# A change to a kernel

A Trainium2 kernel in raw Bass. Each change is traced through the code before it is run; then its result is given, and at the end why.

## The inputs

From the reference program:

~~~python
D_MODEL = 1024
BATCH = 1
SEQ = 128
DEPTH = 2
DEC_BATCH = 1
DEC_SEQ = 512
PAST_LEN = 128
GRID_W = 64
ROPE_THETA = 10000.0
NORM_EPS = 1e-6
Q_BLOCK = 128
NEG_INF = -1e30
DIFF_HEADS = 4
DIFF_QK_DIM = 64
DIFF_V_DIM = 2 * DIFF_QK_DIM
MLA_HEADS = 8
MLA_Q_RANK = 384
MLA_KV_RANK = 256
MLA_NOPE_DIM = 64
MLA_ROPE_DIM = 32
MLA_V_DIM = 64
AB_IN_SIZES = (DIFF_HEADS * 2 * DIFF_QK_DIM, DIFF_HEADS * 2 * DIFF_QK_DIM, DIFF_HEADS * DIFF_V_DIM,
               MLA_Q_RANK, MLA_KV_RANK, MLA_ROPE_DIM)
AB_IN = sum(AB_IN_SIZES)
AB_OUT = DIFF_HEADS * DIFF_V_DIM + MLA_HEADS * MLA_V_DIM
SWA_HEADS = 16
SWA_KV_HEADS = 4
SWA_GROUP = SWA_HEADS // SWA_KV_HEADS
SWA_HEAD_DIM = 64
WINDOW = 128
SWA_OUT = SWA_HEADS * SWA_HEAD_DIM
SWA_IN = SWA_OUT + 2 * SWA_KV_HEADS * SWA_HEAD_DIM
N_EXPERTS = 16
N_GROUPS = 4
EXPERTS_PER_GROUP = N_EXPERTS // N_GROUPS
TOP_K = 2
D_EXPERT = 256
N_AB_LAYERS = (DEPTH + 1) // 2
N_SWA_LAYERS = DEPTH // 2
F32 = jnp.float32
~~~

The reference program's inputs, by name, type and shape:

~~~text
x_prompt: float32 [1, 128, 1024]
x_sample: float32 [1, 512, 1024]
cache_diff_k: float32 [1, 1, 128, 4, 2, 64]
cache_diff_v: float32 [1, 1, 128, 4, 128]
cache_mla_ckv: float32 [1, 1, 128, 256]
cache_mla_krope: float32 [1, 1, 128, 32]
cache_swa_k: float32 [1, 1, 128, 4, 64]
cache_swa_v: float32 [1, 1, 128, 4, 64]
c: float32 [1, 1024]
c_ctx: float32 [1024]
ada_w: float32 [2, 1024, 6144]
ada_b: float32 [2, 6144]
norm1_g: float32 [2, 1024]
norm2_g: float32 [2, 1024]
final_norm_g: float32 [1024]
ab_w_in: float32 [1, 1024, 2208]
diff_lambda: float32 [1, 4, 64]
diff_subln_g: float32 [1, 128]
mla_q_norm_g: float32 [1, 384]
mla_w_qb: float32 [1, 384, 768]
mla_kv_norm_g: float32 [1, 256]
mla_w_kvb: float32 [1, 256, 1024]
ab_w_out: float32 [1, 1024, 1024]
swa_w_in: float32 [1, 1024, 1536]
swa_sink: float32 [1, 16]
swa_w_out: float32 [1, 1024, 1024]
router_w: float32 [1024, 16]
router_bias: float32 [16]
moe_w_gate: float32 [2, 16, 1024, 256]
moe_w_up: float32 [2, 16, 1024, 256]
moe_w_down: float32 [2, 16, 256, 1024]
~~~

## The kernel

This version passes the check below. Parts that the changes do not touch are left out, as marked.

~~~python
import math
from contextlib import ExitStack
import numpy as np
import concourse.bass as bass
from concourse import mybir
F32 = mybir.dt.float32
I32 = mybir.dt.int32
ALU = mybir.AluOpType
ACT = mybir.ActivationFunctionType
AX_X = mybir.AxisListType.X
P = 128
D = 1024
KC = D // P
MT = 5
PROMPT = 4
KT = 6
CACHE_KT, PROMPT_KT = 4, 5
# ... lines 18 to 21 left out
E, F = 16, 256
NG, EPG = 4, 4
NT = (MT * P * 2 + E * (P - 1)) // P
EPS = 1e-6
NEG = -1e30
# ... lines 27 to 32 stand in the diff
    c = np.zeros((P, NCONST), np.float32)
    i = np.arange(P)
    c[:, C_ID:C_ID + P] = np.eye(P)
    c[:, C_TRI:C_TRI + P] = i[:, None] < i[None, :]
    c[:, C_ONE:C_ONE + P] = 1.0
# ... lines 38 to 59 left out
def attention_units(l):
    heads = [("diff", h) for h in range(8)] + [("mla", h) for h in range(8)] if l == 0 else \
        [("swa", h) for h in range(16)]
    units = []
    for p in range(len(heads) // 2):
        for m in range(MT):
            for kind, h in heads[2 * p:2 * p + 2]:
                if m == PROMPT:
                    kts = [PROMPT_KT]
                elif kind == "swa":
                    kts = [t for t in (m - 1, m, m + 1) if 0 <= t < 4] + [CACHE_KT]
                else:
# ... lines 72 to 81 stand in the diff
    return out
def build(nc, x_prompt, x_sample, cache_diff_k, cache_diff_v, cache_mla_ckv, cache_mla_krope, cache_swa_k,
          cache_swa_v, c_s, c_ctx, ada_w, ada_b, norm1_g, norm2_g, final_norm_g, ab_w_in, diff_lambda,
          diff_subln_g, mla_q_norm_g, mla_w_qb, mla_kv_norm_g, mla_w_kvb, ab_w_out, swa_w_in, swa_sink,
          swa_w_out, router_w, router_bias, moe_w_gate, moe_w_up, moe_w_down, consts,
          y_prompt, y_sample, new_diff_k, new_diff_v, new_mla_ckv, new_mla_krope, new_swa_k, new_swa_v):
    with ExitStack() as ctx:
        def sb(name, shape, dt=F32):
            return ctx.enter_context(nc.sbuf_tensor(name, shape, dt))
# ... lines 91 to 94 left out
        def scratch(name, shape, dt=F32):
            return nc.dram_tensor(name, shape, dt, kind="Internal").ap()
        class Repeated:
            def __init__(self, name, total):
                self.sem, self.total = sem(name), total
            def at(self, l, n):
                return l * self.total + n
        ps = ctx.enter_context(nc.psum_tensor("ps", [P, 8, 512], F32))
        X = sb("x_rows", [P, MT * D])
# ... lines 104 to 110 stand in the diff
            v = region[:, at:at + int(np.prod(dims))]
            names = "abcd"[:len(dims)]
            if len(dims) > 1:
                v = v.rearrange(f"p ({' '.join(names)}) -> p {' '.join(names)}", **dict(zip(names[1:], dims[1:])))
            return v
        ident = cst[:, C_ID:C_ID + P]
# ... lines 117 to 122 left out
        w_in = view(A, 0, KC, AB_IN)
        qaT = view(A, KC * AB_IN, 4, MT * P)
        qbT = view(A, 0, MH, MT * P)
        kbT = view(A, 20 * KB, MH, NKEY)
        vb = view(A, 44 * KB, KT, 512)
        w_swa = view(A, 0, KC, SWA_IN)
        w_swao = view(A, 48 * KB, KC, D)
        ada_ring = [[view(R, i * 16 * KB, KC, 512) for i in range(3)] for R in (B, A)]
# ... lines 131 to 144 left out
        radd = [view(ST, i * P, P) for i in range(2)]
        rmul = [view(ST, (2 + i) * P, P) for i in range(2)]
        arow = [view(ST, (4 + i) * P, P) for i in range(2)]
        acol = [view(ST, (6 + i) * P, 96) for i in range(2)]
        ada_out = [[view(A, KC * AB_IN + i * 512, 512) for i in range(2)], [view(ST, 8 * KB + i * 512, 512) for i in range(2)]]
        junk = view(ST, 4 * KB, D)
        qrow = view(ST, 0, 512)
        krow = view(ST, 2 * KB, 512)
        rtmp = view(ST, 4 * KB, 512)
        rtmp2 = view(ST, 6 * KB, 512)
        qlrow = view(ST, 8 * KB, QL)
        cvrow = view(ST, 8 * KB + QL, CKV + KR)
# ... lines 157 to 165 stand in the diff
        xg = [[view(A, at * KB + i * D, D) for i in range(2)] for at in (72, 16)]
        xgT = [[view(A, at * KB + i * D, KC, P) for i in range(2)] for at in (48, 24)]
        yr = [view(H, i * D, D) for i in range(2)]
        aT = [view(H, 8 * KB + i * 2 * P, 2 * P) for i in range(2)]
        ebuf = [view(H, 10 * KB + i * 2 * P, 2 * P) for i in range(2)]
# ... lines 171 to 188 left out
        cache_k = sb("cache_k_rows", [P, 512])
        cache_c = view(ST, 8 * KB + QL + CKV + KR, CKV + KR)
        sqj = sb("square_out", [P, 384])
        ckv_g = sb("ckv_g", [P, CKV])
        ada_cols = [sb(f"ada_cols{l}", [P, 96]) for l in range(2)]
        cin = sb("cond_in", [P, 2, KC])
        cex = sb("cond_exp", [P, 2, KC])
        csil = sb("cond_silu", [P, 2, KC])
        gcols = sb("gain_cols", [P, 4])
        rw = sb("router_w_sb", [P, KC, E])
        rbias = sb("router_bias_sb", [P, E])
        sink8 = sb("sink8", [P, 16])
        lam = sb("lam", [P, 8])
        ss = sb("sum_squares", [P, 16])
        var = sb("variance", [P, 16])
        rstd = sb("rstd", [P, 16])
        mhalf = sb("minus_half", [P, 16])
        nmx = sb("neg_max", [P, 4])
        mxs = sb("row_max", [P, 4])
        rsum = sb("row_sum", [P, 4])
        rrec = sb("row_rec", [P, 4])
        orow = sb("head_rows", [P, 2, P])
        osq = sb("head_squares", [P, P])
        scores = sb("scores", [P, MT, E])
        wsel = sb("wsel", [P, 4, MT])
        slots = sb("slots", [P, 2, MT], I32)
        eidf = sb("eid_f", [P, NT])
        eidi = sb("eid_i", [P, NT], I32)
        idall = sb("slot_ids", [P, NT], I32)
        idt = [sb(f"slot_ids_now{i}", [P, 1], I32) for i in range(2)]
        ada_rows = scratch("ada_rows", [2, 2, 6 * D])
        h2_dram = scratch("h2_rows", [MT * P, D])
        y_dram = scratch("expert_rows", [NT * P, D])
        ld_cst, ld_c, ld_x, ld_x2, ld_small, ld_mod = (sem(n) for n in ("ld_cst", "ld_c", "ld_x", "ld_x2", "ld_small", "ld_mod"))
        ld_ada = [sem(f"ld_ada{i}") for i in range(3)]
        ld_win, ld_lat, ld_cache, ld_vcache = (sem(n) for n in ("ld_win", "ld_lat", "ld_cache", "ld_vcache"))
# ... lines 225 to 231 stand in the diff
        def wide(l, n):
            return sum(len(units[l][b[0]][3]) == 5 for b in blocks[l][:n])
        def due(l, i, what):
            return [(n, b[0]) for n, b in enumerate(blocks[l]) if b[what] == i]
        ld_wout = Repeated("ld_wout", 16)
        ld_gate = Repeated("ld_gate", 32)
# ... lines 238 to 246 left out
        s_s = Repeated("s_scores", UNITS)
        s_nm = Repeated("s_negmax", UNITS)
        s_p = Repeated("s_probs", UNITS)
        s_cmb = sem("s_combined")
        s_t = Repeated("s_probsT", len(blocks[0]))
        s_ta = Repeated("s_pTa", len(blocks[0]))
        s_td = Repeated("s_pTd", wide(0, len(blocks[0])))
        s_o = Repeated("s_pv", len(blocks[0]))
        s_oe = Repeated("s_oevac", len(blocks[0]))
# ... lines 256 to 258 left out
        s_x = Repeated("s_mixT", UNITS // 2)
        s_xe = Repeated("s_mixed", UNITS // 2)
# ... lines 261 to 303 left out
        chain_d = sem("dve_chain")
# ... lines 305 to 309 left out
        scale_of = {"diff": 64 ** -0.5, "mla": MQ ** -0.5, "swa": 64 ** -0.5}
# ... lines 311 to 317 left out
        def q_of(l, u):
            kind, m, h, _ = u
            half = slice((h % 2) * 64, (h % 2) * 64 + 64)
            if kind == "mla":
                return qbT[0:MQ, h, m * P:(m + 1) * P]
            return (qaT if kind == "diff" else qsT)[half, h // 2, m * P:(m + 1) * P]
        def k_of(l, u, kt, n):
            kind, m, h, _ = u
            half = slice((h % 2) * 64, (h % 2) * 64 + 64)
            cols = slice(kt * P, (kt + n) * P)
            if kind == "mla":
                return kbT[0:MQ, h, cols]
            return kaT[half, h // 2, cols] if kind == "diff" else ksT[half, h // 4, cols]
        def v_of(l, u, kt):
            kind, m, h, _ = u
# ... lines 333 to 340 stand in the diff
            return ap.to_broadcast([P, ap.shape[-1]])
        ada_src = ada_w.rearrange("l (p k) n -> l p k n", k=KC)
        kp = "(k p) n -> p k n"
        block = ctx.enter_context(nc.Block())
        @block.sync
        def _(sp):
            sp.dma_start(cin[:, 0, :], c_s.rearrange("a (p k) -> p (a k)", k=KC)).then_inc(ld_c, 16)
            sp.dma_start(cin[:, 1, :], c_ctx.rearrange("(p k) -> p k", k=KC)).then_inc(ld_c, 16)
            def ada_addends(l):
                for q in range(2):
                    sp.dma_start(radd[l][48 * q:48 * q + 48, :], ada_b[l].rearrange("(j p) -> j p", p=P)).then_inc(ld_mod, 16)
                    for j, n, g in ((0, 1, None), (1, 1, norm1_g), (2, 2, None), (4, 1, norm2_g), (5, 1, None)):
                        at = 48 * q + 8 * j
                        src = consts[0:8 * n, C_ONE:C_ONE + P] if g is None else g[l].rearrange("(j p) -> j p", p=P)
                        sp.dma_start(rmul[l][at:at + 8 * n, :], src).then_inc(ld_mod, 16)
            def ada_weights(l, first, end):
                for i in range(12 * l + first, 12 * l + end):
# ... lines 358 to 380 left out
            def load_rows(dst, l, j, s):
                for q in range(2):
                    sp.dma_start(dst[q], row_bc(ada_rows[l, q:q + 1, j * D:(j + 1) * D])).then_inc(s, 16)
# ... lines 384 to 398 left out
            for l in range(2):
                if l == 0:
                    for w, j in enumerate((4, 3)):
                        load_rows([bc[0][:, 2 * w, :], bc[0][:, 2 * w + 1, :]], 0, j, ld_bc.sem)
                    sp.wait_ge(s_s.sem, s_s.at(0, len(units[0])))
                    sp.wait_ge(s_o.sem, s_o.at(0, len(blocks[0])))
# ... lines 405 to 433 left out
                def weights(e, b, down):
                    todo = ((wd[b], moe_w_down),) if down else ((wg[b], moe_w_gate), (wu[b], moe_w_up))
                    for dst, src in todo:
                        sp.dma_start(dst, src[l][bass.ds(e, 1), :, :].rearrange("e (k p) n -> p (e k) n", p=P))\
# ... lines 438 to 471 left out
            for m in range(MT):
                sp.wait_ge(s_fy, m + 1)
                dst = y_prompt.rearrange("a p d -> (a p) d") if m == PROMPT else \
                    y_sample.rearrange("a p d -> (a p) d")[m * P:(m + 1) * P, :]
                sp.dma_start(dst, x_rows[:, m, :]).then_inc(s_fout, 16)
            sp.wait_ge(s_fout, 16 * MT)
        @block.scalar
        def _(act):
            act.wait_ge(ld_c, 32)
            nc.scalar.activation(cex[:], cin[:], ACT.Exp, scale=-1.0).then_inc(s_cexp, 1)
# ... lines 482 to 497 left out
            def norm1_evac(l, m):
                act.wait_ge(s_n1t.sem, s_n1t.at(l, m + 1))
                for k in range(4):
                    ins = nc.scalar.activation(hT[:, k, m * P:(m + 1) * P], ps[:, (m % 2) * 2, k * P:(k + 1) * P],
                                               ACT.Identity, scale=acolumn(l, m, 1, k), bias=acolumn(l, m, 0, k))
                ins.then_inc(s_n1a.sem, 1)
            def first_weighted(l, m):
                act.wait_ge(s_yc[m].sem, s_yc[m].at(l, 32))
                nc.scalar.activation(yc[2 * m], yc[2 * m], ACT.Copy, scale=wsel[:, 0, m:m + 1]).then_inc(s_ya.sem, 1)
            def ada_rows_out(l, first, end):
                for i in range(12 * l + first, 12 * l + end):
# ... lines 509 to 515 left out
                    nc.scalar.activation(ada_out[l][i % 2][0:2, :], ps[0:2, 4 + i % 2, :], ACT.Copy).then_inc(s_adaev, 1)
            ada_rows_out(0, 0, 6)
            act.wait_ge(s_lamp, 1)
            nc.scalar.activation(lam[:, 2:4], lam[:, 0:2], ACT.Exp).then_inc(s_lamx, 1)
# ... lines 520 to 527 left out
            def ab_transposed(m):
                act.wait_ge(s_abt, 4 * m + 2)
                kt = PROMPT_KT if m == PROMPT else m
                nc.scalar.activation(kaT[:, :, kt * P:(kt + 1) * P], ps[:, 1, :].rearrange("p (c t) -> p c t", c=4),
                                     ACT.Copy).then_inc(s_abta, 1)
                act.wait_ge(s_abt, 4 * m + 3)
                for k in range(3):
                    ins = nc.scalar.activation(qlT[:, k, m * P:(m + 1) * P], ps[:, 2, k * P:(k + 1) * P], ACT.Copy,
                                               scale=gcols[:, k:k + 1])
                ins.then_inc(s_abta, 1)
            for m in range(MT):
# ... lines 539 to 552 left out
                nc.scalar.activation(qlrow, ps[:, 4 + n % 4, 0:QL], ACT.Copy, scale=rstd[:, 8:9]).then_inc(s_aba, 1)
                nc.scalar.activation(cvrow[:, 0:CKV], ps[:, 4 + (n + 1) % 4, 0:CKV], ACT.Copy, scale=rstd[:, 9:10])
                nc.scalar.activation(cvrow[:, CKV:], ps[:, 4 + (n + 1) % 4, CKV:CKV + KR], ACT.Copy).then_inc(s_aba, 1)
                act.wait_ge(s_abp, n + 5)
                kt = PROMPT_KT if m == PROMPT else m
                nc.scalar.activation(vd[:, kt, :], ps[:, 4 + (n + 4) % 4, :], ACT.Copy).then_inc(s_aba, 1)
            ab_transposed(MT - 1)
            act.wait_ge(s_abt, 4 * MT + 1)
            nc.scalar.activation(kaT[:, :, CACHE_KT * P:(CACHE_KT + 1) * P], ps[:, 1, :].rearrange("p (c t) -> p c t", c=4),
                                 ACT.Copy).then_inc(s_abta, 1)
            act.wait_ge(s_about, 64)
            act.wait_ge(s_abt, 4 * MT + 2)
            def qb_transposed(m):
                act.wait_ge(s_qbt, 2 * m + 2)
                nc.scalar.activation(qbT[0:MQ, 4:8, m * P:(m + 1) * P],
                                     ps[0:MQ, (m % 2) * 2 + 1, :].rearrange("p (c t) -> p c t", c=4), ACT.Copy)\
                    .then_inc(s_qbta, 1)
            for j in range(2 * MT):
                m, half = divmod(j, 2)
                if m >= 2 and half == 0:
                    act.wait_ge(s_qbt, 2 * (m - 1))
                act.wait_ge(s_qbp, j + 1)
                nc.scalar.activation(qbrow[m % 2][:, half * 384:(half + 1) * 384], ps[:, 4 + j % 4, 0:384], ACT.Copy)\
                    .then_inc(s_qba, 1)
                if half and m:
                    qb_transposed(m - 1)
            qb_transposed(MT - 1)
            for kt in range(KT):
                act.wait_ge(s_kvp, 2 * kt + 1)
                nc.scalar.activation(vb[:, kt, :], ps[:, 4 + (2 * kt) % 4, :], ACT.Copy).then_inc(s_kva, 1)
            def attention(l):
                U = units[l]
                n = len(U)
                for i in range(n + 5):
                    if i < n:
# ... lines 588 to 601 stand in the diff
                        w = min(len(U[u][3]), 4)
                        act.wait_ge(s_t.sem, s_t.at(l, b + 1))
                        nc.scalar.activation(pT[b % 2][:, 0:w, :],
                                             ps[:, 4, 0:w * P].rearrange("p (c t) -> p c t", c=w), ACT.Copy)\
                            .then_inc(s_ta.sem, 1)
                    for _, u in due(l, i, 3):
                        j = u // 2
                        kind, m, h, _ = U[2 * j]
                        chunk = h // 2 + (4 if kind == "mla" else 0)
                        act.wait_ge(s_x.sem, s_x.at(l, j + 1))
                        dst = hT[:, chunk, m * P:(m + 1) * P]
                        if kind == "diff":
                            ins = nc.scalar.activation(dst, ps[:, 7, 0:P], ACT.Copy, scale=lam[:, 5:6])
                        else:
                            ins = nc.scalar.activation(dst, ps[:, 7, 0:P], ACT.Copy)
                        ins.then_inc(s_xe.sem, 1)
            def norm2(l):
                for m in range(MT + 3):
                    if m < MT:
                        act.wait_ge(s_xup.sem, s_xup.at(l, m + 1))
                        if m:
                            act.wait_ge(s_n2ss.sem, s_n2ss.at(l, m))
                        nc.scalar.activation(junk, x_rows[:, m, :], ACT.Square, accum_out=ss[:, m:m + 1])\
                            .then_inc(s_n2ss.sem, 1)
                    if 2 <= m <= MT + 1:
                        act.wait_ge(s_n2t.sem, s_n2t.at(l, m - 1))
                        nc.scalar.activation(xgT[l][m % 2][:, 0:4, :],
                                             ps[:, 4, :].rearrange("p (c t) -> p c t", c=4), ACT.Copy)\
                            .then_inc(s_n2a.sem, 1)
                    if m >= 3:
                        act.wait_ge(s_rt.sem, s_rt.at(l, m - 2))
                        nc.scalar.activation(scores[:, m - 3, :], ps[:, 6, 0:E], ACT.Exp, scale=-1.0)\
                            .then_inc(s_rx.sem, 1)
            def experts(l):
                def gathered(i, b):
                    t = 2 * i + b
                    act.wait_ge(s_mt[l], t + 1)
                    nc.scalar.activation(xgT[l][b][:, 0:4, :], ps[:, 0, :].rearrange("p (c t) -> p c t", c=4),
                                         ACT.Copy).then_inc(s_xea[l], 1)
                def silu(i, b):
                    t = 2 * i + b
                    act.wait_ge(s_gu[l], t + 1)
                    nc.scalar.activation(ebuf[b], ps[:, 2 + b, 0:2 * P], ACT.Exp, scale=-1.0).then_inc(s_ex[l], 1)
                def out_rows(i, b):
                    act.wait_ge(s_dn[l], 2 * i + b + 1)
                    act.wait_ge(s_yw[l][b], 16 * i + 16)
                    nc.scalar.activation(yr[b][:, 0:512], ps[:, 4 + 2 * b, :], ACT.Copy).then_inc(s_yea[l], 1)
# ... lines 649 to 668 left out
            act.wait_ge(s_t.sem, s_t.at(0, len(blocks[0])))
            act.wait_ge(s_o.sem, s_o.at(0, len(blocks[0])))
# ... lines 671 to 681 left out
            def sw_transposed(m, kt):
                if kt != CACHE_KT:
                    act.wait_ge(s_swt, 3 * m + 1)
                    nc.scalar.activation(qsT[:, 0:4, m * P:(m + 1) * P], ps[:, 0, :].rearrange("p (c t) -> p c t", c=4),
                                         ACT.Copy).then_inc(s_swta, 1)
# ... lines 687 to 689 left out
                nc.scalar.activation(ksT[:, :, kt * P:(kt + 1) * P], ps[:, 2, :].rearrange("p (c t) -> p c t", c=4),
                                     ACT.Copy).then_inc(s_swta, 1)
# ... lines 692 to 697 left out
            act.wait_ge(s_t.sem, s_t.at(1, len(blocks[1])))
            act.wait_ge(s_o.sem, s_o.at(1, len(blocks[1])))
# ... lines 700 to 763 left out
        def _(dve):
# ... lines 765 to 771 left out
            ts = nc.vector.tensor_scalar
# ... lines 773 to 784 left out
            link(ts(lam[:, 5:6], gcols[:, 3:4], 1.0 - LAMBDA_INIT, None, ALU.mult))
            link(ts(sink8[:], sink8[:], 8.0, None, ALU.mult))
            def variance(at, n, width, *, out):
                ts(var[:, at:at + n], ss[:, at:at + n], 1.0 / width, EPS, ALU.mult, ALU.add).then_inc(out, 1)
# ... lines 789 to 791 left out
            def ada(l):
# ... lines 793 to 797 left out
                link(nc.vector.scalar_tensor_tensor(out=arow[l][0:96, :], in0=ps[0:96, 2 + l, 0:P],
                                                    scalar=cst[0:96, C_SCL:C_SCL + 1], in1=radd[l][0:96, :],
                                                    op0=ALU.add, op1=ALU.add))
# ... lines 801 to 803 left out
            def normed(l, m):
# ... lines 805 to 807 left out
                ts(xn[l][m % 2], x_rows[:, m, :], rstd[:, m:m + 1], None, ALU.mult).then_inc(s_xn.sem, 1)
            def norm1_evac(l, m):
                dve.wait_ge(s_n1t.sem, s_n1t.at(l, m + 1))
                for k in range(4, KC):
                    ins = ts(hT[:, k, m * P:(m + 1) * P], ps[:, (m % 2) * 2 + 1, (k - 4) * P:(k - 3) * P],
                             acolumn(l, m, 1, k), acolumn(l, m, 0, k), ALU.mult, ALU.add)
# ... lines 814 to 821 left out
            def rope(dst, src, m, dim, heads, done=None):
# ... lines 823 to 831 left out
                return tt(dst, t, t2, ALU.add)
# ... lines 833 to 836 left out
            def latents_transposed(kt, n):
                dve.wait_ge(s_abt, n)
                nc.vector.tensor_copy(ckvT[:, :, kt * P:(kt + 1) * P], ps[:, 3, 0:2 * P].rearrange("p (c t) -> p c t", c=2))
                nc.vector.tensor_copy(krT[0:KR, kt * P:(kt + 1) * P], ps[0:KR, 3, 2 * P:3 * P]).then_inc(s_abtd, 2 if n % 4 == 0 else 1)
            for m in range(MT):
                n = 5 * m
                dve.wait_ge(s_abss, 2 * m + 2)
                ts(var[:, 8:9], ss[:, 8:9], 1.0 / QL, EPS, ALU.mult, ALU.add)
                ts(var[:, 9:10], ss[:, 9:10], 1.0 / CKV, EPS, ALU.mult, ALU.add).then_inc(s_abvar, 1)
# ... lines 846 to 893 left out
            def attention(l):
                U = units[l]
                n = len(U)
                def rows_out(b, u):
                    kind, m, h, _ = U[u]
                    j = u // 2
                    col = slice(u % 4, u % 4 + 1)
                    dve.wait_ge(s_o.sem, s_o.at(l, b + 1))
                    if j >= 2 and (kind == "diff" or u % 2 == 0):
                        dve.wait_ge(s_x.sem, s_x.at(l, j - 1))
                    if kind == "diff":
                        ts(orow[:, j % 2, :], ps[:, 6, 0:P], rrec[:, (u - 1) % 4:(u - 1) % 4 + 1], None, ALU.mult)\
                            .then_inc(s_oe.sem, 1)
                        dve.wait_ge(s_oe.sem, s_oe.at(l, b + 1))
                        link(nc.vector.tensor_tensor_reduce(out=osq[:], in0=orow[:, j % 2, :], in1=orow[:, j % 2, :],
                                                            scale=1.0, scalar=0.0, op0=ALU.mult, op1=ALU.add,
                                                            accum_out=ss[:, 12 + j % 2:13 + j % 2]))
                        variance(12 + j % 2, 1, P, out=s_ovar.sem)
                    else:
                        link(nc.vector.reciprocal(rrec[:, col], rsum[:, col]))
                        half = slice((u % 2) * 64, (u % 2) * 64 + 64)
                        ts(orow[:, j % 2, half], ps[:, 6, 0:64], rrec[:, col], None, ALU.mult).then_inc(s_oe.sem, 1)
                        if u % 2:
                            dve.wait_ge(s_oe.sem, s_oe.at(l, b + 1))
                            if l or j:
                                dve.wait_ge(s_or.sem, s_or.at(l, j))
                            dve.sem_inc(s_or.sem, 1)
                for i in range(n + 3):
                    if 0 < i < n and i % 2 == 0 and U[i - 1][0] == "diff":
                        w = len(U[i - 1][3]) * P
                        first, second = (slice(u % 4, u % 4 + 1) for u in (i - 2, i - 1))
                        dve.wait_ge(s_p.sem, s_p.at(l, i))
                        link(nc.vector.reciprocal(rrec[:, first], rsum[:, first]),
# ... lines 927 to 939 stand in the diff
                                for j, kt in enumerate(kts[:-1]):
                                    if kt != m:
                                        s = sc[:, j * P:(j + 1) * P]
                                        todo.append(tt(s, s, masks[kt - m], ALU.add))
                            todo.append(nc.vector.tensor_copy(sc[:, w:w + 1], sink8[:, h:h + 1]))
                            link(*todo)
                            w += 1
                        link(nc.vector.tensor_reduce(mxs[:, i % 4:i % 4 + 1], sc[:, 0:w], AX_X, ALU.max))
                        ts(nmx[:, i % 4:i % 4 + 1], mxs[:, i % 4:i % 4 + 1], -scale_of[kind], None, ALU.mult)\
                            .then_inc(s_nm.sem, 1)
                    if i >= 5 and i % 2 and U[i - 5][0] == "diff":
                        j = (i - 5) // 2
# ... lines 952 to 965 stand in the diff
                if l == 0:
                    dve.wait_ge(ld_x2, 32)
                dve.wait_ge(ld_bc.sem, ld_bc.at(l, 64))
                for m in range(MT + 2):
                    if m < MT:
                        for half in range(2):
                            j = 2 * m + half
                            cols = slice(half * 512, half * 512 + 512)
                            dve.wait_ge(s_op.sem, s_op.at(l, j + 1))
                            t = (prow_a, prow_b)[half]
                            tt(t, ps[:, j % 4, :], gate[cond(m)][:, cols], ALU.mult).then_inc(s_oped.sem, 1)
                            dve.wait_ge(s_oped.sem, s_oped.at(l, j + 1))
                            ins = tt(x_rows[:, m, cols], x_rows[:, m, cols], t, ALU.add)
                        ins.then_inc(s_xup.sem, 1)
                    if 1 <= m <= MT:
# ... lines 981 to 990 left out
                        tt(h2, h2, bc[l][:, 2 + cond(u), :], ALU.add).then_inc(s_h2.sem, 1)
# ... lines 992 to 1004 left out
            def route(l):
                sc4 = scores[:].rearrange("p m (g e) -> p m g e", g=NG)
                dve.wait_ge(s_rx.sem, s_rx.at(l, MT))
                link(ts(scores[:], scores[:], 1.0, None, ALU.add))
                link(nc.vector.reciprocal(scores[:], scores[:]))
                link(tt(sel.rearrange("p m g e -> p m (g e)"), scores[:], rbias[:].unsqueeze(1).broadcast_to([P, MT, E]), ALU.add))
                s20 = sel.rearrange("p m g e -> p (m g) e")
                link(tt(pairs[:, :, 0:3], s20[:, :, 0:3], s20[:, :, 1:4], ALU.add),
                     tt(pairs[:, :, 3:5], s20[:, :, 0:2], s20[:, :, 2:4], ALU.add),
                     tt(pairs[:, :, 5:6], s20[:, :, 0:1], s20[:, :, 3:4], ALU.add))
# ... lines 1015 to 1017 left out
                link(nc.vector.tensor_reduce(ing, prod.rearrange("p m g e -> p m e g"), AX_X, ALU.add))
                first_of(ing, oh1)
                link(nc.vector.scalar_tensor_tensor(out=ing2, in0=oh1, scalar=NEG, in1=ing, op0=ALU.mult, op1=ALU.add))
# ... lines 1021 to 1024 left out
                tt(mask, o1, o2, ALU.add).then_inc(s_mask.sem, 1)
                for w, o in ((0, o1), (1, o2)):
                    link(tt(prod, sc4, o, ALU.mult))
                    link(nc.vector.tensor_reduce(wsel[:, w, :], prod.rearrange("p m g e -> p m (g e)"), AX_X, ALU.add))
                link(tt(wsel[:, 2, :], wsel[:, 0, :], wsel[:, 1, :], ALU.add))
# ... lines 1030 to 1037 left out
                for m in range(1, MT):
                    link(tt(pref[:, m, :], pref[:, m - 1, :], tot[:, m - 1, :], ALU.add))
                link(tt(cnt, pref[:, MT - 1, :], tot[:, MT - 1, :], ALU.add))
                link(tt(cum, cum, pref, ALU.add))
                link(tt(thr_hit, cnt.unsqueeze(2).broadcast_to([P, E, MT]),
                        cst[:, C_THR:C_THR + 80].rearrange("p (e k) -> p e k", e=E), ALU.is_gt))
                link(nc.vector.tensor_reduce(ntile, thr_hit, AX_X, ALU.add))
                link(tt(le_hit, ntile.unsqueeze(1).broadcast_to([P, E, E]),
                        cst[:, C_LE:C_LE + E * E].rearrange("p (e k) -> p e k", e=E), ALU.mult))
                link(nc.vector.tensor_reduce(ends, le_hit, AX_X, ALU.add))
                link(tt(hit, ends.unsqueeze(1).broadcast_to([P, NT, E]),
                        cst[:, C_IOTA:C_IOTA + NT * E].rearrange("p (t e) -> p t e", e=E), ALU.is_le))
                link(nc.vector.tensor_reduce(eidf[:], hit, AX_X, ALU.add))
                link(ts(eidf[:], eidf[:], float(E - 1), None, ALU.min))
                nc.vector.tensor_copy(eidi[:], eidf[:]).then_inc(s_slots.sem, 1)
                link(tt(starts, ends, ntile, ALU.subtract))
                link(ts(starts, starts, float(P), None, ALU.mult))
                link(tt(slot, cum, starts.unsqueeze(1).broadcast_to([P, MT, E]), ALU.add))
                for w, o in ((0, o1), (1, o2)):
                    link(tt(prod.rearrange("p m g e -> p m (g e)"), slot, o.rearrange("p m g e -> p m (g e)"), ALU.mult))
                    link(nc.vector.tensor_reduce(slotf[:, w * MT:(w + 1) * MT], prod.rearrange("p m g e -> p m (g e)"),
                                                 AX_X, ALU.add))
                link(nc.vector.tensor_copy(slots[:].rearrange("p w m -> p (w m)"), slotf),
                     ts(slotd, slotf, 1.0 / P, None, ALU.mult))
                tiles = cst[:, C_IOTA:C_IOTA + NT * E:E].unsqueeze(1).broadcast_to([P, 2 * MT, NT])
                link(tt(slot_ge, slotd.unsqueeze(2).broadcast_to([P, 2 * MT, NT]), tiles, ALU.is_ge))
                link(nc.vector.tensor_reduce(slotn, slot_ge, AX_X, ALU.add),
                     tt(slot_hi[:, :, 0:NT - 1], slot_ge[:, :, 0:NT - 1], slot_ge[:, :, 1:NT], ALU.subtract),
                     nc.vector.tensor_copy(slot_hi[:, :, NT - 1:NT], slot_ge[:, :, NT - 1:NT]))
                link(nc.vector.scalar_tensor_tensor(out=slotn, in0=slotn, scalar=-float(P), in1=slotf, op0=ALU.mult, op1=ALU.add))
# ... lines 1068 to 1074 left out
            def experts(l):
# ... lines 1076 to 1080 left out
                def silu(i, b):
                    t = 2 * i + b
                    dve.wait_ge(s_ex[l], t + 1)
                    ts(ebuf[b], ebuf[b], 1.0, None, ALU.add).then_inc(s_mc[l], 1)
# ... lines 1085 to 1111 left out
            def combine(l, m):
# ... lines 1113 to 1117 left out
                tt(x_rows[:, m, :], x_rows[:, m, :], a, ALU.add).then_inc(s_comb[l], 1)
# ... lines 1119 to 1141 left out
            for m in range(MT):
                for o in range(3):
# ... lines 1144 to 1159 left out
                    kt = PROMPT_KT if m == PROMPT else m
# ... lines 1161 to 1188 left out
        def _(pe):
            mm = nc.tensor.matmul
# ... lines 1191 to 1210 left out
            def ada_finish(l):
                pe.wait_ge(s_adac, l + 1)
                nc.tensor.transpose(ps[0:96, 2 + l, 0:P], acol[l], ident).then_inc(s_adat, 1)
                pe.wait_ge(s_adar, l + 1)
                nc.tensor.transpose(ps[:, 4 + l, 0:96], arow[l][0:96, :], ident[0:96, 0:96]).then_inc(s_adat2, 1)
                pe.wait_ge(s_adacol, l + 1)
            def norm1(l):
                for m in range(MT):
# ... lines 1219 to 1222 left out
                    for k in range(KC):
                        ins = nc.tensor.transpose(ps[:, (m % 2) * 2 + k // 4, (k % 4) * P:(k % 4 + 1) * P],
                                                  xn[l][m % 2][:, k * P:(k + 1) * P], ident)
# ... lines 1226 to 1240 left out
            def ab_transposes(m, q, k, ql, cv):
# ... lines 1242 to 1244 left out
                for bank, row, n in ((0, q, 4), (1, k, 4), (2, ql, 3)):
                    if row is None:
                        continue
                    for c in range(n):
                        ins = nc.tensor.transpose(ps[:, bank, c * P:(c + 1) * P], row[:, c * P:(c + 1) * P], ident)
                    ins.then_inc(s_abt, 1)
                for c in range(2):
                    nc.tensor.transpose(ps[:, 3, c * P:(c + 1) * P], cv[:, c * P:(c + 1) * P], ident)
                nc.tensor.transpose(ps[0:KR, 3, 2 * P:3 * P], cv[:, CKV:CKV + KR], ident).then_inc(s_abt, 1)
# ... lines 1254 to 1256 left out
            for m in range(MT):
                for o, grp in enumerate(AB_ORDER):
# ... lines 1259 to 1261 left out
                    for k in range(KC):
                        ins = mm(ps[:, 4 + n % 4, 0:w], hT[:, k, m * P:(m + 1) * P], w_in[:, k, at:at + w],
# ... lines 1264 to 1276 left out
            def qb_transposes(m):
# ... lines 1278 to 1281 left out
                for h in range(MH):
                    ins = nc.tensor.transpose(ps[0:MQ, (m % 2) * 2 + h // 4, (h % 4) * P:(h % 4 + 1) * P],
                                              qbrow[m % 2][:, h * MQ:(h + 1) * MQ], ident)
                    if h % 4 == 3:
                        ins.then_inc(s_qbt, 1)
            for m in range(MT + 1):
                if m < MT:
                    for half in range(2):
                        j = 2 * m + half
                        if j >= 4:
                            pe.wait_ge(s_qba, j - 3)
                        for k in range(3):
                            ins = mm(ps[:, 4 + j % 4, 0:384], qlT[:, k, m * P:(m + 1) * P],
                                     wqb[:, k, half * 384:(half + 1) * 384], start=(k == 0), stop=(k == 2))
# ... lines 1296 to 1299 left out
            for n in range(14):
# ... lines 1301 to 1307 left out
                for k in range(2):
                    if is_v:
                        kt = n // 2
                        ins = mm(ps[:, 4 + n % 4, :], ckvT[:, k, kt * P:(kt + 1) * P], wkvb[:, k, 512:1024],
                                 start=(k == 0), stop=(k == 1))
                    else:
# ... lines 1314 to 1316 left out
                        ins = mm(ps[:, 4 + n % 4, 0:w], wkvb[:, k, p * P:(p + 1) * P], ckvT[:, k, cols],
# ... lines 1318 to 1326 left out
            def attention(l):
                U = units[l]
                n = len(U)
                def times_values(b, u):
                    pe.wait_ge(s_ta.sem, s_ta.at(l, b + 1))
                    if wide(l, b + 1):
                        pe.wait_ge(s_td.sem, s_td.at(l, wide(l, b + 1)))
                    if b:
                        pe.wait_ge(s_oe.sem, s_oe.at(l, b))
                    kts = U[u][3]
                    for j, kt in enumerate(kts):
                        ins = mm(ps[:, 6, 0:v_width(U[u])], pT[b % 2][:, j, :], v_of(l, U[u], kt),
                                 start=(j == 0), stop=(j == len(kts) - 1))
                    ins.then_inc(s_o.sem, 1)
# ... lines 1341 to 1355 stand in the diff
                        else:
                            pe.wait_ge(s_p.sem, s_p.at(l, u + 1))
                        if b:
                            pe.wait_ge(s_ta.sem, s_ta.at(l, b))
                            if wide(l, b):
# ... lines 1361 to 1369 stand in the diff
                        pe.wait_ge(s_or.sem, s_or.at(l, j + 1))
                        if j:
                            pe.wait_ge(s_xe.sem, s_xe.at(l, j))
                        nc.tensor.transpose(ps[:, 7, 0:P], orow[:, j % 2, :], ident).then_inc(s_x.sem, 1)
            def out_and_router(l, w_out):
                pe.wait_ge(s_xe.sem, s_xe.at(l, len(units[l]) // 2))
                pe.wait_ge(ld_wout.sem, ld_wout.at(l, 16))
                for m in range(MT + 3):
                    if m < MT:
                        for half in range(2):
                            j = 2 * m + half
                            if j >= 4:
                                pe.wait_ge(s_oped.sem, s_oped.at(l, j - 3))
                            for k in range(KC):
                                ins = mm(ps[:, j % 4, :], hT[:, k, m * P:(m + 1) * P],
                                         w_out[:, k, half * 512:(half + 1) * 512], start=(k == 0), stop=(k == KC - 1))
                            ins.then_inc(s_op.sem, 1)
                    if 2 <= m <= MT + 1:
# ... lines 1388 to 1392 left out
                        for k in range(KC):
                            ins = nc.tensor.transpose(ps[:, 4 + k // 4, (k % 4) * P:(k % 4 + 1) * P],
                                                      xg[l][u % 2][:, k * P:(k + 1) * P], ident)
                        ins.then_inc(s_n2t.sem, 1)
                    if m >= 3:
# ... lines 1398 to 1402 left out
                        for k in range(KC):
                            ins = mm(ps[:, 6, 0:E], xgT[l][u % 2][:, k, :], rw[:, k, :], start=(k == 0), stop=(k == KC - 1))
# ... lines 1405 to 1407 left out
                mm(ps[:, 7, 0:80], tri, m80, start=True, stop=True)
                mm(ps[:, 7, 80:160], ones, m80, start=True, stop=True).then_inc(s_cnt.sem, 1)
# ... lines 1410 to 1412 left out
                for j in range(2 * MT):
                    ins = mm(ps[:, 3, 0:NT], slot_lo[:, j, :], slot_hi[:, j, :], start=(j == 0), stop=(j == 2 * MT - 1))
# ... lines 1415 to 1420 left out
            def experts(l):
                def gathered(i, b):
# ... lines 1423 to 1427 left out
                    for k in range(KC):
                        ins = nc.tensor.transpose(ps[:, k // 4, (k % 4) * P:(k % 4 + 1) * P],
                                                  xg[l][b][:, k * P:(k + 1) * P], ident)
                    ins.then_inc(s_mt[l], 1)
                def gate_up(i, b):
# ... lines 1433 to 1436 left out
                    for q, w in enumerate((wg[b], wg[b], wu[b], wu[b])):
                        for k in range(KC):
                            ins = mm(ps[:, 2 + b, q * P:(q + 1) * P], w[:, k, (q % 2) * P:(q % 2 + 1) * P],
                                     xgT[l][b][:, k, :], start=(k == 0), stop=(k == KC - 1))
                    ins.then_inc(s_gu[l], 1)
                def down(i, b):
# ... lines 1443 to 1447 left out
                    for half in range(2):
                        for q in range(2):
                            ins = mm(ps[:, 4 + 2 * b + half, :], aT[b][:, q * P:(q + 1) * P],
                                     wd[b][:, q, half * 512:(half + 1) * 512], start=(q == 0), stop=(q == 1))
# ... lines 1452 to 1472 left out
            def sw_transposes(m, q, k):
# ... lines 1474 to 1476 left out
                if q is not None:
                    for c in range(KC):
                        ins = nc.tensor.transpose(ps[:, c // 4, (c % 4) * P:(c % 4 + 1) * P], q[:, c * P:(c + 1) * P], ident)
                        if c % 4 == 3:
                            ins.then_inc(s_swt, 1)
                for c in range(4):
                    ins = nc.tensor.transpose(ps[:, 2, c * P:(c + 1) * P], k[:, c * P:(c + 1) * P], ident)
# ... lines 1484 to 1486 left out
            for m in range(MT):
                for o in range(3):
# ... lines 1489 to 1491 left out
                    for k in range(KC):
                        ins = mm(ps[:, 4 + n % 4, :], hT[:, k, m * P:(m + 1) * P], w_swa[:, k, o * 512:(o + 1) * 512],
# ... lines 1494 to 1531 left out
~~~

## The check

Each version is built for the chip and then run in the instruction-level simulator with its race detector on. The run must end, and the outputs must be finite and agree with the reference within bounds. A version can fail by a data race, a semaphore race, a deadlock, NaN or inf, wrong values, a read of memory that it has not written, or a refusal by the build. The simulator fills memory that was never written with NaN and refuses most reads of bytes that still belong to an earlier tile.

## Change 1, to the kernel above

~~~diff
--- before.py
+++ after.py
@@ -27,6 +27,7 @@
 LAMBDA_INIT = 0.8 - 0.6 * math.exp(-0.3 * 0)
 SWA_IN = 1536
 KB = 256
+SW = MT * P
 (C_ID, C_TRI, C_ONE, C_M1, C_M2, C_C64, C_S64, C_C32, C_S32, C_THR, C_IOTA, C_LE, C_CODE, C_TOK, C_SCL,
  C_LO, NCONST) = np.cumsum([0, P, P, P, P, P, 256, 256, P, P, 80, NT * E, E * E, 4, MT, 1, P]).tolist()
 def constants():
@@ -72,10 +73,10 @@
                     kts = [0, 1, 2, 3, CACHE_KT]
                 units.append((kind, m, h, kts))
     return units
-def pieces(kts):
+def pieces(kts, first):
     out = []
     for j, t in enumerate(kts):
-        if out and t == out[-1][1] + out[-1][2] and j % 4:
+        if out and t == out[-1][1] + out[-1][2] and (first + j) % 4:
             out[-1][2] += 1
         else:
             out.append([j * P, t, 1])
@@ -104,7 +105,7 @@
         H = sb("region_h", [P, 20 * KB])
         A = sb("region_a", [P, 80 * KB])
         B = sb("region_b", [P, 48 * KB])
-        ST = sb("region_st", [P, 12 * KB])
+        ST = sb("region_st", [P, 25 * KB // 2])
         G = sb("region_g", [P, 8 * KB])
         cst = sb("cst", [P, NCONST])
         def view(region, at, *dims):
@@ -157,9 +158,8 @@
         qbrow = [view(ST, 0, 768), view(ST, 8 * KB, 768)]
         qsrow = view(ST, 0, D)
         ksrow = view(ST, 8 * KB, 4, 2, 64)
-        prow = [view(ST, i * 644, 644) for i in range(2)]
-        prow_diff = prow + [view(A, 56 * KB + i * 644, 644) for i in range(2)]
-        pT = [view(ST, 1288 + i * 640, MT, P) for i in range(2)]
+        prow = [view(ST, i * SW, SW) for i in range(3)]
+        pT = [view(ST, 3 * SW + i * SW, MT, P) for i in range(2)]
         gate = [view(G, i * D, D) for i in range(2)]
         xn = [gate, [view(ST, 0, D), view(ST, 8 * KB, D)]]
         bc = [view(A, at * KB, 4, D) for at in (56, 0)]
@@ -225,7 +225,7 @@
         units = [attention_units(l) for l in range(2)]
         UNITS = len(units[0])
         assert UNITS == len(units[1])
-        blocks = [[(u, u + 2, u + 3, u + 5) if kind == "diff" else (u, u + 1, u + 2, u + 4 if u % 2 else None)
+        blocks = [[(u, u + 2, u + 3, u + 5 if u % 2 else None)
                    for u, (kind, *_) in enumerate(units[l]) if kind != "diff" or u % 2] for l in range(2)]
         def block_of(l, u):
             return [b[0] for b in blocks[l]].index(u)
@@ -333,8 +333,8 @@
             if kind == "diff":
                 return vd[:, kt, (h // 2) * P:(h // 2 + 1) * P]
             return vb[:, kt, h * 64:(h + 1) * 64] if kind == "mla" else vs[:, kt, (h // 4) * 64:(h // 4 + 1) * 64]
-        def probs(l, u):
-            return prow_diff[u % 4] if units[l][u][0] == "diff" else prow[u % 2]
+        def score_row(u, w):
+            return ps[:, 0:4, :].rearrange("p a b -> p (a b)")[:, (u % 3) * SW:(u % 3) * SW + w]
         def v_width(u):
             return P if u[0] == "diff" else 64
         def row_bc(ap):
@@ -588,14 +588,14 @@
                         kind, m, h, kts = U[i]
                         w = len(kts) * P + (kind == "swa")
                         act.wait_ge(s_nm.sem, s_nm.at(l, i + 1))
-                        if i >= 2:
-                            u = i - 4 if U[i - 2][0] == "diff" else i - 2
-                            if u >= 0 and U[u][0] == "diff" and u % 2 == 0:
+                        if i >= 3:
+                            u = i - 3
+                            if U[u][0] == "diff" and u % 2 == 0:
                                 act.wait_ge(s_cmb, u // 2 + 1)
-                            elif u >= 0:
+                            else:
                                 act.wait_ge(s_t.sem, s_t.at(l, block_of(l, u) + 1))
-                        sc = ps[:, 2 * (i % 2):2 * (i % 2) + 2, :].rearrange("p a b -> p (a b)")[:, 0:w]
-                        nc.scalar.activation(probs(l, i)[:, 0:w], sc, ACT.Exp, bias=nmx[:, i % 4:i % 4 + 1],
+                        sc = score_row(i, w)
+                        nc.scalar.activation(prow[i % 3][:, 0:w], sc, ACT.Exp, bias=nmx[:, i % 4:i % 4 + 1],
                                              scale=scale_of[kind], accum_out=rsum[:, i % 4:i % 4 + 1])\
                             .then_inc(s_p.sem, 1)
                     for b, u in due(l, i, 1):
@@ -927,13 +927,13 @@
                              nc.vector.reciprocal(rrec[:, second], rsum[:, second]))
                         link(nc.vector.scalar_tensor_tensor(out=rrec[:, second], in0=rsum[:, first], scalar=lam[:, 4:5],
                                                             in1=rrec[:, second], op0=ALU.mult, op1=ALU.mult))
-                        nc.vector.scalar_tensor_tensor(out=probs(l, i - 1)[:, 0:w], in0=probs(l, i - 1)[:, 0:w],
-                                                       scalar=rrec[:, second], in1=probs(l, i - 2)[:, 0:w], op0=ALU.mult, op1=ALU.add).then_inc(s_cmb, 1)
+                        nc.vector.scalar_tensor_tensor(out=prow[(i - 1) % 3][:, 0:w], in0=prow[(i - 1) % 3][:, 0:w],
+                                                       scalar=rrec[:, second], in1=prow[(i - 2) % 3][:, 0:w], op0=ALU.mult, op1=ALU.add).then_inc(s_cmb, 1)
                     if i < n:
                         kind, m, h, kts = U[i]
                         w = len(kts) * P
                         dve.wait_ge(s_s.sem, s_s.at(l, i + 1))
-                        sc = ps[:, 2 * (i % 2):2 * (i % 2) + 2, :].rearrange("p a b -> p (a b)")
+                        sc = score_row(i, SW)
                         if kind == "swa":
                             todo = []
                             if m != PROMPT:
@@ -952,14 +952,11 @@
                         dve.wait_ge(s_orstd.sem, s_orstd.at(l, j + 1))
                         ts(orow[:, j % 2, :], orow[:, j % 2, :], rstd[:, 12 + j % 2:13 + j % 2], None, ALU.mult)\
                             .then_inc(s_or.sem, 1)
-                    products = due(l, i, 2)
-                    for b, u in products[:-1]:
-                        rows_out(b, u)
                     for b, u in due(l, i, 1):
                         if len(U[u][3]) == 5:
                             dve.wait_ge(s_t.sem, s_t.at(l, b + 1))
                             nc.vector.tensor_copy(pT[b % 2][:, 4, :], ps[:, 5, 0:P]).then_inc(s_td.sem, 1)
-                    for b, u in products[-1:]:
+                    for b, u in due(l, i, 2):
                         rows_out(b, u)
             def out_and_norm2(l):
                 dve.wait_ge(ld_gate.sem, ld_gate.at(l, 32))
@@ -1341,15 +1338,14 @@
                 for i in range(n + 5):
                     if i < n:
                         u = U[i]
-                        if i >= 2:
-                            pe.wait_ge(s_p.sem, s_p.at(l, i - 1))
-                        for col, kt, w in pieces(u[3]):
-                            ins = mm(ps[:, 2 * (i % 2) + col // 512, col % 512:col % 512 + w * P], q_of(l, u),
+                        if i >= 3:
+                            pe.wait_ge(s_p.sem, s_p.at(l, i - 2))
+                        if i:
+                            pe.wait_ge(s_s.sem, s_s.at(l, i))
+                        for col, kt, w in pieces(u[3], (i % 3) * MT):
+                            ins = mm(score_row(i, SW)[:, col:col + w * P], q_of(l, u),
                                      k_of(l, u, kt, w), start=True, stop=True)
                         ins.then_inc(s_s.sem, 1)
-                    products = due(l, i, 2)
-                    for b, u in products[:-1]:
-                        times_values(b, u)
                     for b, u in due(l, i, 1):
                         if U[u][0] == "diff":
                             pe.wait_ge(s_cmb, u // 2 + 1)
@@ -1361,9 +1357,9 @@
                                 pe.wait_ge(s_td.sem, s_td.at(l, wide(l, b)))
                         for j in range(len(U[u][3])):
                             ins = nc.tensor.transpose(ps[:, 4 + j // 4, (j % 4) * P:(j % 4 + 1) * P],
-                                                      probs(l, u)[:, j * P:(j + 1) * P], ident)
+                                                      prow[u % 3][:, j * P:(j + 1) * P], ident)
                         ins.then_inc(s_t.sem, 1)
-                    for b, u in products[-1:]:
+                    for b, u in due(l, i, 2):
                         times_values(b, u)
                     for _, u in due(l, i, 3):
                         j = u // 2
~~~

### Trace

1. The hunks, in order.
- `SW = 640`.
- `pieces(kts, first)`: a piece breaks where `(first + j) % 4 == 0`.
- `ST` grows from 3072 to 3200 floats, 512 bytes per partition.
- `prow` becomes three rows of 640 at ST 0, 640, 1280; `prow_diff` goes; `pT` moves to ST 1920 and 2560.
- `blocks`: every kind uses `(u, u+2, u+3, u+5)`.
- `score_row(u, w)`: three rows of 640 columns in PSUM banks 0 to 3, at flat columns 0, 640, 1280.
- ScalarE: waits about unit `i - 3` on `s_cmb` or `s_t`; Exp reads `score_row`, writes `prow[i % 3]`.
- VectorE: the combine uses `prow[(i-1) % 3]` and `prow[(i-2) % 3]`; `sc = score_row(i, SW)`; the early `rows_out` goes.
- TensorE: waits `s_p >= i - 2` and `s_s >= i`; matmuls into `score_row`; the early `times_values` goes; transposes read `prow[u % 3]`.

2. Shapes. `pT[1]` ends at 2560 + 640 = 3200, the size of `ST`. The widest row is 5 × 128 = 640 for diff and mla, and 4 × 128 + 1 = 513 for swa; both fit in 640. The SBUF total is not formed here; the named regions come to about 180 KiB and the growth is half a KiB.

3. Does a matmul cross a bank? With kts `[0,1,2,3,4]`: i = 0, first = 0, gives pieces j 0..3 and j 4, flat 0..512 (bank 0) and 512..640 (bank 1). i = 1, first = 5, breaks at j = 3: flat 640..1024 (bank 1) and 1024..1280 (bank 2). i = 2, first = 10, breaks at j = 2: flat 1280..1536 (bank 2) and 1536..1920 (bank 3). Each output stays in one bank. All have `start=True, stop=True`, so clearing written-bits of a shared bank leaves data alone and nothing accumulates later.

4. Bank ownership. Before, `ps[:, 2 * (i % 2):2 * (i % 2) + 2, :]` gave even units banks 0 and 1 and odd units banks 2 and 3. Now row 0 spans banks 0 and 1, row 1 banks 1 and 2, row 2 banks 2 and 3. Rows 0 and 1 share bank 1; rows 1 and 2 share bank 2. All accesses cover 128 partitions, so every quadrant is shared.

5. Is the TensorE write of unit 1 ordered against the readers of unit 0? Layer 0, units 0 and 1 are diff heads 0 and 1 at m = 0, five key tiles each.
- TensorE, i = 0: writes flat 0..640, increments `s_s` to 1.
- TensorE, i = 1: `if i >= 3` skips the `s_p` wait; `pe.wait_ge(s_s.sem, s_s.at(l, i))` needs `s_s >= 1`. It then writes flat 640..1024, bank 1 columns 128..512.
- VectorE, i = 0: `dve.wait_ge(s_s.sem, s_s.at(l, i + 1))` needs the same `s_s >= 1`, then `tensor_reduce(mxs..., sc[:, 0:w], AX_X, ALU.max)` reads flat 0..640, including bank 1 columns 0..128.
One increment releases both. TensorE has no wait on `s_nm` or `s_p` before that write, and VectorE does not wait for `s_s >= 2`. The columns are disjoint, but the Trainium skill, page "PSUM — Partial Sum Buffer", states that two engines on one bank and quadrant collide even at disjoint columns, and that guarding must go by bank, not address. This is an unordered TensorE write against a VectorE read in bank 1, at the second unit of the first attention.

6. The same holds for ScalarE. Exp of unit 0 waits `s_nm >= 1` and reads bank 1 columns 0..128. VectorE i = 1 waits `s_s >= 2` and reads flat 640..1280, banks 1 and 2, with no `s_p` wait at odd i. The same page of the Trainium skill counts a ScalarE read against a VectorE read of one bank as a collision too. In a middle trip, i = 4 (row 1) waits `s_p >= 2`, covering Exp of units 0 and 1 only, while units 2 (banks 2, 3) and 3 (banks 0, 1) can still be read as it writes banks 1 and 2. The last unit, i = 79, is row 1 and a prompt unit: it writes flat 640..768 in bank 1, while unit 78, one tile at flat 0..128, lies in bank 0; that trip is clean.

7. Reuse of a score row by address. Unit i overwrites the row of i − 3 after `s_p >= i - 2`, the Exp of i − 3, which itself followed `s_nm` and so the max. By bytes this closes; it does not help steps 5 and 6.

8. `prow` reuse. Exp i = 3 writes `prow[0]`, read by the combine of units 0 and 1: waits `s_cmb >= 1`. Exp i = 4 writes `prow[1]`, read by transposes of block 0: waits `s_t >= block_of(1) + 1 = 1`. For mla and swa, u = i − 3 always has a block, and its transposes are the reader. Closed by those two waits.

9. Deadlock? Block 0 is (1, 3, 4, 6). VectorE i = 2 combines after `s_p >= 2`, raising `s_cmb`. TensorE i = 3 waits `s_p >= 1`, writes scores, waits `s_cmb >= 1`, transposes. ScalarE i = 3 does Exp 3, then the `pT` copy after `s_t >= 1`; Exp 4 needs `s_t >= 1`, already met. For mla unit u: transposes at u + 2 need `s_p >= u + 1`, the copies come at u + 2, the product at u + 3, `rows_out` at u + 3. VectorE runs to i = n + 2 = 82, which covers u + 3 for u = 79; TensorE and ScalarE run to n + 4 = 84, covering u + 5. Every wait points to an earlier step or an earlier place in the same step.

10. Removed early blocks. Product steps u + 3 are now distinct, so `due(l, i, 2)` holds at most one entry and no wait is lost. `pT[b % 2]` is rewritten at u + 2 after `s_t >= b + 1`; the product of block b − 2 was issued before those transposes, but a completion order between matmul and transpose rests on program-order completion of matmuls, unchanged in kind.

11. `rsum` slots. `rows_out` of mla unit u now sits at VectorE step u + 3, after the `s_nm` increment for unit u + 3. Exp u + 4 rewrites `rsum[:, u % 4]` after `s_nm >= u + 5`, raised at step u + 4, behind the linked reciprocal. Ordered. `orow[:, j % 2]` keeps its `s_x >= j - 1` wait; `s_x` for pair j − 2 comes at TensorE step 2j + 2, before the product of unit 2j at 2j + 3.

12. Weighing. Shapes, bank fit, SBUF reuse and wait cycles close. The fault of step 5 is unordered on every schedule and is met at layer 0, unit 1: TensorE writes bank 1 while VectorE reads bank 1, both released by `s_s >= 1`. Step 6 repeats it with ScalarE. The forecast is a failure as a PSUM bank conflict, a data race; a pass would need a detector that tracks only bytes.

Verdict before the run: it fails with a data race (chance of passing: 22 in 100).

### Result

The version failed with a data race.

~~~text
PsumBankConflict: PSUM bank conflict (core 0): PE WRITE(ps) and the earlier DVE READ(ps) both use PSUM bank 1, partitions 0-31, and nothing orders them: the earlier instruction is DVE instruction #163 and engine PE is only synchronized with DVE instructions through #162.
Prior Instruction I-2591 : DVE TensorReduce wait:S[s_scores]>=1 out=[dt.float32@row_max_set:[[4, 128], [1, 1]]] in=[dt.float32@ps_set:[[4096, 128], [1, 640]]] op=AluOpType.max axis=AxisListType.X  update:S[dve_chain]++1
Current Instruction I-6254 :  PE Matmult wait:S[s_scores]>=1 out=[dt.float32@ps_set+640:[[4096, 128], [1, 384]]] in=[dt.float32@region_b_set+795136:[[12288, 64], [1, 384]], dt.float32@region_a_set+1328384:[[20480, 64], [1, 128]]] start_tensor_calc=True stop_tensor_calc=True tile_size=(64, 128) tile_position=(64, 0) 
~~~

## Trying a fix

Steps 4 and 5 found it: the PE Matmult at ps+640 is unit 1, the DVE TensorReduce over 640 columns is unit 0, both released by `s_scores` >= 1 in bank 1. Every reader needs whole banks: `score_row` must alternate two-bank pairs, with reuse waiting `s_p >= i - 1`. Serialising readers would forbid overlap.

~~~diff
--- before.py
+++ after.py
@@ -335,5 +335,5 @@
             return vb[:, kt, h * 64:(h + 1) * 64] if kind == "mla" else vs[:, kt, (h // 4) * 64:(h // 4 + 1) * 64]
         def score_row(u, w):
-            return ps[:, 0:4, :].rearrange("p a b -> p (a b)")[:, (u % 3) * SW:(u % 3) * SW + w]
+            return ps[:, 0:4, :].rearrange("p a b -> p (a b)")[:, (u % 2) * 1024:(u % 2) * 1024 + w]
         def v_width(u):
             return P if u[0] == "diff" else 64
@@ -1339,9 +1339,7 @@
                     if i < n:
                         u = U[i]
-                        if i >= 3:
-                            pe.wait_ge(s_p.sem, s_p.at(l, i - 2))
-                        if i:
-                            pe.wait_ge(s_s.sem, s_s.at(l, i))
-                        for col, kt, w in pieces(u[3], (i % 3) * MT):
+                        if i >= 2:
+                            pe.wait_ge(s_p.sem, s_p.at(l, i - 1))
+                        for col, kt, w in pieces(u[3], (i % 2) * 8):
                             ins = mm(score_row(i, SW)[:, col:col + w * P], q_of(l, u),
                                      k_of(l, u, kt, w), start=True, stop=True)
~~~

Adjacent units now use banks 0 and 1 or banks 2 and 3. Unit i reuses a pair only after Exp of i - 2, which follows its max, so bank and byte reuse close together. The three `prow` rows, uniform blocks and larger `ST` stay. Their waits recount without a cycle. The remaining risk is the moved `pT[1]`, up to column 3200, meeting a left-out user of `ST`; its printed neighbours finish before attention. Chance of passing: 87 in 100.

The patched version passed the check.

The run bears out the two-bank pairs with `s_p >= i - 1`; it was not made on a chip. The patch cures the fault and gives up the third PSUM score row and the matmuls one unit further ahead. The `first` argument, now 0 or 8, no longer changes any piece. Dropping the `s_s` wait was not tested alone. The sentences before the patch are stricter than the rule: a reader does not need whole banks, and the two-bank pairs are one cure among others, since accesses to a shared bank are also safe when waits order them. That the neighbours of `pT[1]` "finish before attention" is partly a guess: uses of `ada_out[1]` stand in left-out lines.

## Why change 1 failed

The rule that decides the case comes from the Trainium skill, "PSUM — Partial Sum Buffer": two engines on one bank and quadrant collide even at disjoint columns, so order must go by bank and quadrant. On a chip, an overlap in time raises `PSUM_COLLISION` and can corrupt the read (not run).

Before the change, `ps[:, 2 * (i % 2):2 * (i % 2) + 2, :]` kept neighbouring units in separate banks, and the wait `s_p >= i - 1` guarded the reuse of a pair.

The trace in hindsight. Step 5 decided it: it named the engines, the bank and the wait that both sides share.

Step 2 is false in "the named regions come to about 180 KiB": the five `region_` tensors total 20 + 80 + 48 + 12.5 + 8 = 168.5 KiB, or 188.5 KiB with `x_rows`. The build accepted the size. Step 1 is inexact on `blocks`: the last entry is `u + 5` only for odd u, and `None` for even mla and swa units.

The doubt of step 12 is settled: the detector tracks banks, not only bytes. What step 11 calls "the linked reciprocal" goes through `link`, whose lines are left out. The conflicts of step 6 were not reported by the failing run, which stopped at the first one. The patched version keeps the three `prow` rows, the block schedule and the moved `pT` of steps 8 to 11, and it passed.

To carry over. When a change repacks PSUM buffers at a stride that is not a multiple of 512 fp32 columns, list the banks each buffer spans and check that every writer and reader of neighbouring buffers on different engines is ordered by bank and quadrant, not by address.
